# A change to a kernel

A Trainium2 kernel in raw Bass. Each change is traced through the code before it is run; then its result is given, and at the end why.

## The inputs

From the reference program:

~~~python
D_MODEL = 1024
BATCH = 1
SEQ = 512
DEPTH = 2
CTX_LEN = 256
GRID_W = 64
N_BRANCH = 4
BRANCH_W = D_MODEL // N_BRANCH
MLA_HEADS = 4
MLA_NOPE = 64
MLA_ROPE = 32
MLA_V = 64
MLA_Q_LORA = 256
MLA_KV_LORA = 128
ML_HEADS = 4
ML_DH = 64
ML_CONV = 3
ML_CHUNK = 64
GLA_HEADS = 4
GLA_DK = 32
GLA_DV = 64
GLA_RANK = 16
GLA_TAU = 16.0
GLA_CHUNK = 64
DIFF_HEADS = 4
DIFF_DQK = 32
DIFF_DV = 64
ROPE_DIM = 32
ROPE_BASE = 10000.0
Q_BLOCK = 128
N_EXPERTS = 16
EC_CAPACITY = 2
EXPERT_FF = 1408
NEG_BIG = -1e30
EPS = 1e-6
MLA_COLS = (MLA_Q_LORA, MLA_KV_LORA, MLA_ROPE)
ML_COLS = (2 * ML_HEADS * ML_DH, ML_HEADS * ML_DH, ML_HEADS * ML_DH, 2 * ML_HEADS, 2 * ML_HEADS)
GLA_COLS = (GLA_HEADS * GLA_DK, GLA_HEADS * GLA_DK, GLA_HEADS * GLA_DV, GLA_HEADS * GLA_DV, 2 * GLA_RANK)
DIFF_COLS = (DIFF_HEADS * 2 * DIFF_DQK, DIFF_HEADS * 2 * DIFF_DQK, DIFF_HEADS * DIFF_DV)
MIXER_COLS = (sum(MLA_COLS), sum(ML_COLS), sum(GLA_COLS), sum(DIFF_COLS))
N_IN = sum(MIXER_COLS)
~~~

The reference program's inputs, by name, type and shape:

~~~text
x: float32 [1, 512, 1024]
c: float32 [1, 1024]
ctx: float32 [1, 256, 1024]
c_ctx: float32 [1024]
w_ada: float32 [2, 1024, 6144]
b_ada: float32 [2, 6144]
g_mix_pre: float32 [2, 1024]
g_mix_post: float32 [2, 1024]
g_ffn_pre: float32 [2, 1024]
g_ffn_post: float32 [2, 1024]
w_in: float32 [2, 1024, 3024]
g_q_lat: float32 [2, 256]
w_uq: float32 [2, 256, 384]
g_kv_lat: float32 [2, 128]
w_ukv: float32 [2, 128, 512]
w_conv: float32 [2, 3, 512]
b_conv: float32 [2, 512]
b_igate: float32 [2, 2, 4]
b_fgate: float32 [2, 2, 4]
g_mlstm_out: float32 [2, 256]
w_alpha2: float32 [2, 2, 16, 128]
b_alpha: float32 [2, 2, 128]
g_gla_out: float32 [2, 256]
diff_lambda: float32 [2, 4, 32]
g_diff_out: float32 [2, 256]
w_branch: float32 [2, 4, 256, 1024]
w_gate: float32 [2, 1024, 4096]
b_gate: float32 [2, 4096]
w_out: float32 [2, 1024, 1024]
w_router: float32 [2, 1024, 16]
w_e_gate: float32 [2, 16, 1024, 1408]
w_e_up: float32 [2, 16, 1024, 1408]
w_e_down: float32 [2, 16, 1408, 1024]
~~~

## The kernel

This version passes the check below. Parts that the changes do not touch are left out, as marked.

~~~python
import math
from contextlib import ExitStack
import numpy as np
import concourse.bass as bass
from concourse import mybir
F32 = mybir.dt.float32
ALU = mybir.AluOpType
AF = mybir.ActivationFunctionType
AX = mybir.AxisListType
P = 128
D = 1024
KD = D // P
CTX, LAT = 256, 512
T = CTX + LAT
NT = T // P
CT = CTX // P
DEPTH = 2
# ... lines 18 to 20 left out
CAP_L, CAP_C = 2 * LAT // NE, 2 * CTX // NE
# ... lines 22 to 24 left out
SLOTS = 3
SLOT = KD * 512
# ... lines 27 to 65 left out
def constants():
    c = np.zeros((P, CONST_W), np.float32)
    def put(name, a):
# ... lines 69 to 73 left out
    same = (s // 64) == (t // 64)
# ... lines 75 to 91 left out
        self.eng, self.sems, self.own = eng, sems, own
        self.n, self.k, self.per, self.e = {}, {}, {}, None
# ... lines 94 to 102 left out
    def nth(self, name, by=1):
        return self.value(name, by)
    def begin(self, e, per):
        self.e, self.per, self.k = e, per, {}
# ... lines 107 to 110 left out
def hybrid_layers(nc, I, out, stop=None):
    ctx = ExitStack()
    with ctx:
        def sb(name, cols):
            return ctx.enter_context(nc.sbuf_tensor(name, [P, cols], F32))
# ... lines 116 to 118 left out
        ring = sb("ring", SLOTS * SLOT)
# ... lines 120 to 135 left out
        psum = ctx.enter_context(nc.psum_tensor("psum", [P, 4096], F32))
        banks = [psum[:, i * 512:(i + 1) * 512] for i in range(8)]
        def cc(name):
            s, w = CO[name]
            return const[:, s:s + w]
# ... lines 141 to 143 left out
        ident, ones = cc("ident"), cc("ones")
        names = ["dve_order", "act_order", "pool_order", "a_done", "a_free", "d_done", "d_free", "x_free", "row_free", "pv_done",
                 "g_done", "g_free", "s_done", "s_free", "t_done", "t_free", "wbr0", "wbr1", "x_saved", "x_back", "ml_stored", "ml_bc0", "ml_bc1", "ml_bc2", "ml_bc3",
                 "const_in", "pack_in", "x_in", "w_in0", "w_in1", "w_in2", "w_ht", "w_xn0", "w_xn1", "w_half", "out_done", "x_new", "amod",
                 "silc", "sc_zero", "mod", "mrow", "ssq", "ms", "rt", "xn", "mla_q", "mla_c", "mla_kr", "mla_r", "mla_n", "mla_tm", "mla_kv", "mla_rope",
                 "att_max", "att_p", "att_a", "hs_ms", "hs_rt", "branch_done", "y_ready", "ml_raw", "ml_conv", "ml_qk", "ml_x",
# ... lines 150 to 156 stand in the diff
                l, p = divmod(int(name[3:]), PIECES_ADA)
                return 512, I["w_ada"][l, p]
# ... lines 159 to 165 left out
            c0 = sum(W_IN_SPLIT[:i])
# ... lines 167 to 179 left out
        SHARED = {0: (0, 0), 5: (0, 1), 1: (1, 0), 6: (1, 1), 2: (2, 0)}
# ... lines 181 to 183 left out
        rings = {"a": [(0, (0, 1, 2, 6, 7))], "d": [(0, (3, 4, 5))], "g": [(0, (6, 7))], "t": [(0, (6, 7))]}
# ... lines 185 to 187 left out
        def score_bank(maps, i):
            if maps == 2:
                return psum[:, 0:2048].rearrange("p (m t) -> p m t", m=2)
            at = (0, 6)[i % 2]
            return psum[:, at * 512:at * 512 + T].unsqueeze(1)
        def segs(L, queries=False):
            return [(CTX, LAT)] if (L == DEPTH - 1 and queries) else [(CTX, LAT), (0, CTX)]
        def qtiles(L):
            return list(range(CT if L == DEPTH - 1 else 0, NT))
        def chunks(L):
            return range(CTX if L == DEPTH - 1 else 0, T, 256)
        def unit(L, u):
# ... lines 200 to 202 left out
            else:
                dt, x = divmod(r, len(chunks(L)))
            return n_, dt, chunks(L)[x]
        def branch_units(L):
            return KD * len(chunks(L))
        def ml_quota(L):
            m = (branch_units(L) - ML_GAP - ML_END) // 4
            assert 4 * m + ML_GAP + ML_END == branch_units(L)
            head = [sum(j == k * NT // m for k in range(m)) for j in range(NT)]
            return head * 4
        MG_ROWS = 6
        def xn_first(L):
# ... lines 215 to 224 stand in the diff
        def df_quota(L):
            q = [1] * 8 + [2] * 11 + [1] * 5 if len(chunks(L)) == 3 else [1] * 10 + [2, 1, 2, 1, 2, 1]
            assert DF_GAP + sum(q) + DF_END + PER_CHUNK == 2 * branch_units(L)
            return q
        def df_chunk(L, i, ago):
            x, r = divmod(i + 1 - ago, PER_CHUNK)
            return x - 1 if r == 0 and 0 < x <= len(chunks(L)) else None
        def ready_at(L, x):
            return sum(len(chunks(l)) for l in range(L)) + x + 1
        def area(start, cols):
            assert start + cols <= WORK_W, (start, cols)
            return work[:, start:start + cols]
        def views(spec):
            at, d = 0, {}
# ... lines 239 to 274 left out
        m_bc = [m_sc, area(RAW + 4 * T + NT * 260, 2 * T), area(RAW + 6 * T + NT * 260, 2 * T), area(RAW + 8 * T + NT * 260, 2 * T)]
        m_bc = [x.rearrange("p (d t) -> p d t", d=2) for x in m_bc]
# ... lines 277 to 294 stand in the diff
        d_y = area(6 * T, NT * 256).rearrange("p (t c) -> p t c", t=NT)
        d_sc = area(8 * T, NT * 256)
# ... lines 297 to 317 left out
        e_hid = xr[:, 4 * T:4 * T + FF]
        e_sg = xr[:, 4 * T + FF:4 * T + FF + 1024].rearrange("p (b n) -> p b n", b=2)
        e_row = xr[:, 0:2048].rearrange("p (j n) -> p j n", j=2)
        e_diag = xr[:, 2048:4096].rearrange("p (j k c) -> p j k c", j=2, k=KD)
        facc = YTr.rearrange("p (t d) -> p t d", t=NT)
        selT = sb("selT", 2 * P)[:, :].rearrange("p (x c) -> p x c", x=2)
        early_diag = [area(0, 2048).rearrange("p (j k c) -> p j k c", j=2, k=KD),
                      xr[:, 2048:3072].rearrange("p (j k c) -> p j k c", j=1, k=KD)]
        summed = [psum[:, b * 512:b * 512 + D] for b in (0, 4)]
        FIRST = (CT, CT + 1)
        n_xn = xr[:, 4096:6144].rearrange("p (j n) -> p j n", j=2)
# ... lines 329 to 345 left out
        s_ge = small[:, 376:400].rearrange("p (d c) -> p d c", d=2)
# ... lines 347 to 355 left out
        def parts(n, cap):
# ... lines 357 to 363 left out
        def _(pe):
            c = Order(pe, sems, None)
            st = {"a": 0, "d": 0, "g": 0, "s": 0, "t": 0, "unit": 0}
            def job(kind):
                n = st[kind]
                start, of = rings[kind][-1]
                if n - start >= len(of):
                    pe.wait_ge(sems[kind + "_free"], n - len(of) + 1)
                st[kind] = n + 1
                return ring_bank(kind, n)
            def ring(kind, of):
                pe.wait_ge(sems[kind + "_free"], st[kind])
                rings[kind].append((st[kind], of))
            def all_free(kind):
                pe.wait_ge(sems[kind + "_free"], st[kind])
# ... lines 379 to 381 left out
            def stir(kind, n):
                start, of = rings[kind][-1]
                if st[kind] - start >= len(of):
                    pe.wait_ge(sems[kind + "_free"], st[kind] - len(of) + 1)
                stir_bank(ring_bank(kind, st[kind]), n)
# ... lines 387 to 421 left out
            def ada_rows(q):
# ... lines 423 to 426 left out
                for k in range(KD):
                    at = 32 * (k % 4)
# ... lines 429 to 431 left out
            def ada_rows2(q):
                b = job("a")
                for i in range(2):
# ... lines 435 to 437 left out
                    for k in range(KD):
                        at = 32 * (k % 4)
# ... lines 440 to 458 left out
            def merge_units(L, count):
                for _ in range(count):
                    n_, dt, off = unit(L, st["unit"])
                    st["unit"] += 1
                    half, d4 = divmod(dt, 4)
                    n = PIECE[L, f"mg{n_}{half}"]
                    m = 2 * n_ + half
                    if n_ == 3 and dt == 0:
                        pe.wait_ge(sems["df_ready"], ready_at(L, (off - chunks(L)[0]) // 256))
                    if d4 == 0 and off == chunks(L)[0]:
                        if half == 0 and n_ < 3:
                            pe.wait_ge(sems["branch_done"], 4 * L + n_ + 1)
                        weights(n)
                        pe.wait_ge(sems[f"wbr{m % 2}"], 16 * (4 * L + m // 2 + 1))
                    w = slot(n)
                    b = job("g")
                    for k in range(KD):
                        pe.matmul(b[:, 0:256], w[:, k, d4 * P:(d4 + 1) * P], HT[:, k, off:off + 256], start=(k == 0), stop=(k == KD - 1))
                    for i in range(2):
                        ins = pe.matmul(b[:, 256:512], wbr[:, m % 2, i, d4 * P:(d4 + 1) * P], YT[:, n_ % 2, i, off:off + 256],
                                        start=(i == 0), stop=(i == 1))
                    ins.then_inc(sems["g_done"], 1)
                    if d4 == 3 and off == chunks(L)[-1]:
                        used(n, "g")
# ... lines 483 to 518 left out
                        pe.wait_ge(sems["d_free"], marks["turned", off][1])
# ... lines 520 to 543 left out
                    ins.then_inc(sems["d_done"], 1)
# ... lines 545 to 550 left out
                ins.then_inc(sems["d_done"], 1)
# ... lines 552 to 575 left out
            def attention(L, items, maps, q, k, p, PT, v):
                def scores(i, it):
                    n = sum(n for _, n in key_pieces(it[1]))
                    if st["s"] >= groups:
                        pe.wait_ge(sems["s_free"], st["s"] - groups + 1)
                    st["s"] += 1
                    b = score_bank(maps, i)
                    for at in range(0, n, 512):
                        ln = min(n - at, 512)
                        for m in range(maps):
                            ins = pe.matmul(b[:, m, at:at + ln], q(it, m), k(it, m, at, ln), start=True, stop=True)
                    ins.then_inc(sems["s_done"], 1)
                def turn(i, it):
# ... lines 589 to 591 left out
                    keys = range(sum(n for _, n in key_pieces(it[1])) // P)
# ... lines 593 to 595 left out
                def weigh(i, it):
                    pe.wait_ge(sems["d_free"], marks["T", L, maps, it])
                    b = job("d")
                    keys = range(sum(n for _, n in key_pieces(it[1])) // P)
# ... lines 600 to 602 left out
                    ins.then_inc(sems["d_done"], 1)
                pe.wait_ge(sems["s_free"], st["s"])
# ... lines 605 to 629 left out
                pe.wait_ge(sems["s_free"], st["s"])
# ... lines 631 to 634 left out
            def mlstm(L):
# ... lines 636 to 652 left out
                for part, src in enumerate((m_g, m_F)):
                    for d in range(2):
                        for t in range(NT):
                            at = part * 96 + (d * NT + t) * 8
                            ins = pe.transpose(b[:, at:at + 8], src[0:8, d, t * P:(t + 1) * P], ident[0:8, 0:8])
                ins.then_inc(sems["d_done"], 1)
                pe.wait_ge(sems["ml_qk"], c.nth("ml_qk"))
                quota = ml_quota(L)
                def products(h, j):
                    hp = (h % 2) * 64
                    for off, n in (QS if j < CT else QS[:1]):
                        b = job("d")
                        pe.matmul(b[:, 0:n], m_qk[hp:hp + 64, 2 + h // 2, j * P:(j + 1) * P],
                                       m_qk[hp:hp + 64, h // 2, off:off + n], start=True, stop=True).then_inc(sems["d_done"], 1)
                for h in range(4):
                    products(h, 0)
                    for j in range(NT):
# ... lines 670 to 678 left out
                        for d in range(2):
                            ts = ml_tiles(L, d, j)
# ... lines 681 to 689 left out
            def gla(L):
# ... lines 691 to 695 left out
                for off, n in QS:
# ... lines 697 to 701 left out
                w = slot(n0 + 1)
                for t in range(NT):
# ... lines 704 to 753 stand in the diff
                ring("g", (6, 7))
            def diff(L):
# ... lines 756 to 785 left out
            def merge(L):
# ... lines 787 to 803 left out
                def route(t):
# ... lines 805 to 809 left out
                    if t == QT[-1]:
                        ins.then_inc(sems["d_done"], 1)
# ... lines 812 to 848 left out
            def moe(L):
                pe.wait_ge(sems["aff"], c.nth("aff"))
                for off, n in QS:
# ... lines 852 to 854 left out
                    ins.then_inc(sems["d_done"], 1)
# ... lines 856 to 867 left out
                ins.then_inc(sems["d_done"], 1)
# ... lines 869 to 873 left out
                pe.wait_ge(sems["a_free"], st["a"])
                pe.wait_ge(sems["d_free"], st["d"])
# ... lines 876 to 891 left out
                    pe.wait_ge(sems["rows_in"], c.nth("rows_in", 16))
# ... lines 893 to 896 left out
                    ins.then_inc(sems["rows_t"], 1)
# ... lines 898 to 931 left out
                            ins.then_inc(sems["gu"], 1)
                    def turn_hidden(g):
                        pe.wait_ge(sems["hid"], c.nth("hid"))
# ... lines 935 to 940 left out
                        ins.then_inc(sems["hid_t"], 1)
                    def down(i):
                        if two or i == 2:
                            pe.wait_ge(sems["hid_f"], c.nth("hid_f"))
# ... lines 945 to 963 left out
                        ins.then_inc(sems["ys"], 1)
                    pe.wait_ge(sems["xs"], c.nth("xs"))
# ... lines 966 to 970 left out
                        pe.wait_ge(sems["ys_a"], c.nth("ys_a"))
                        pe.wait_ge(sems["ys_d"], c.nth("ys_d"))
# ... lines 973 to 978 left out
                        pe.wait_ge(sems["sel_c"], c.nth("sel_c"))
# ... lines 980 to 982 left out
                        pe.wait_ge(sems["hid_f"], c.nth("hid_f"))
# ... lines 984 to 989 left out
                        pe.wait_ge(sems["hid_f"], c.nth("hid_f"))
# ... lines 991 to 993 left out
                        pe.wait_ge(sems["ys_a"], c.nth("ys_a"))
                        pe.wait_ge(sems["ys_d"], c.nth("ys_d"))
# ... lines 996 to 1003 left out
                    ins.then_inc(sems["sel_t"], 1)
# ... lines 1005 to 1014 left out
                    ins.then_inc(sems["fsum"], 1)
# ... lines 1016 to 1040 left out
                pe.wait_ge(sems["ys_a"], c.nth("ys_a"))
                pe.wait_ge(sems["ys_d"], c.nth("ys_d"))
# ... lines 1043 to 1046 left out
            for L in range(DEPTH):
                SEG, QS, QT = segs(L), segs(L, True), qtiles(L)
# ... lines 1049 to 1069 left out
                            pe.wait_ge(sems["fsum_free"], c.nth("fsum_free", 2))
# ... lines 1071 to 1078 left out
        def _(act):
            c = Order(act, sems, "act_order")
            st = {"unit": 0}
            def do(*a, **kw):
                c.seq(act.activation(*a, **kw))
            def copy(dst, src):
                c.seq(act.activation(dst, src, AF.Copy))
            def bank():
                return ring_bank("a", c.n["a_done"] - 1)
# ... lines 1088 to 1117 left out
            def gates(L, count):
                for _ in range(count):
                    n_, dt, off = unit(L, st["unit"])
                    st["unit"] += 1
                    n = c.nth("g_done")
                    act.wait_ge(sems["g_done"], n)
                    if n > 2:
                        act.wait_ge(sems["g_free"], n - 2)
                    do(gb[:, n % 2, :], ring_bank("g", n - 1)[:, 0:256], AF.Tanh, scale=0.5, bias=pk("b_gate")[:, n_ * 8 + dt:n_ * 8 + dt + 1])
                    act.sem_inc(sems["gate"], 1)
# ... lines 1128 to 1227 left out
            def softmax(L, items, maps, p, scale):
                for i, it in enumerate(items):
                    if maps == 1 and L == 0 and i >= 3:
                        ada_step(i - 3)
                    if i >= 2:
                        act.wait_ge(sems["d_done"], marks[("T", L, maps, items[i - 2])])
# ... lines 1234 to 1236 left out
                    for m in range(maps):
                        do(p(i % 2, m)[:, 0:n], b[:, m, 0:n], AF.Exp, scale=scale,
                           bias=s_nb[:, i % 2, m:m + 1], accum_out=s_sum[:, i % 2, m:m + 1])
# ... lines 1240 to 1256 left out
            def mlstm(L):
                for i in range(4):
                    for off, n in (QS if i < 2 else SEG):
                        act.wait_ge(sems["a_done"], c.nth("a_done"))
                        b = bank()
                        at = 1 if off == 0 else 259
# ... lines 1263 to 1284 left out
                quota = ml_quota(L)
                for h in range(4):
                    act.wait_ge(sems[f"ml_bc{h}"], c.nth(f"ml_bc{h}", 16))
                    for j in range(NT):
# ... lines 1289 to 1291 left out
                        for d in range(2):
                            for a, z in ml_runs(L, d, j):
                                do(m_W[:, j % 2, d, a:z], m_bc[h][:, d, a:z], AF.Exp, scale=-1.0,
                                   bias=m_gE[:, (d * NT + j) * 8 + 4 * d + h:(d * NT + j) * 8 + 4 * d + h + 1])
# ... lines 1296 to 1300 left out
            def gla(L):
# ... lines 1302 to 1317 left out
                for t in range(NT):
                    act.wait_ge(sems["a_done"], c.nth("a_done"))
                    b = bank()
                    copy(g_v[:, t, :], b[:, 0:256])
                    if t in QT:
                        do(YT[:, 0, t // 3, (t % 3) * 256:(t % 3) * 256 + 256], b[:, 256:512], AF.Silu)
                    act.sem_inc(sems["a_free"], 1)
                for d in range(2):
                    for off, n in SEG:
                        act.wait_ge(sems["a_done"], c.nth("a_done"))
                        b = bank()
# ... lines 1329 to 1350 stand in the diff
                do(s_lam[:, 2:4], s_lam[:, 0:2], AF.Exp)
                act.sem_inc(sems["lam_e"], 1)
# ... lines 1353 to 1414 left out
            def moe(L):
# ... lines 1416 to 1424 left out
                def hidden(g):
                    act.wait_ge(sems["gu"], c.nth("gu"))
# ... lines 1427 to 1432 left out
                    act.sem_inc(sems["silu"], 1)
                    c.nth("gu")
                def turned(g):
                    act.wait_ge(sems["hid_t"], c.nth("hid_t"))
                    n = min(4, NF - 4 * g)
                    copy(e_hidT[:, 4 * g:4 * g + n, 0:cap], banks[(4, 5, 4)[g]][:, 0:n * cap].rearrange("p (f j) -> p f j", f=n))
                    act.sem_inc(sems["hid_f"], 1)
                def expert(last):
# ... lines 1441 to 1451 left out
                    act.wait_ge(sems["ys"], c.nth("ys", 3))
                    do(e_ys[0:CAP_L, 0:512], banks[6][0:CAP_L, :], AF.Copy, scale=s_sel[0:CAP_L, 1, 0:1])
                    for q in range(2 if cap != 64 else 0):
                        do(e_ys[CAP_L:CAPS, 256 * q:256 * q + 256], banks[4][32 * q:32 * q + CAP_C, 0:256], AF.Copy,
                           scale=s_sel[32 * q:32 * q + CAP_C, 1, 1:2])
                    act.sem_inc(sems["ys_a"], 1)
                act.sem_inc(sems["ys_a"], 1)
# ... lines 1459 to 1467 left out
                for x in range(n + 2 * more):
                    if x < n:
                        t = order[x]
                        if x < 2:
                            act.wait_ge(sems["fsum"], c.nth("fsum"))
# ... lines 1473 to 1492 left out
            for L in range(DEPTH):
                SEG, QS, QT = segs(L), segs(L, True), qtiles(L)
# ... lines 1495 to 1518 left out
        def _(dve):
# ... lines 1520 to 1522 left out
            def bank():
                return ring_bank("d", c.n["d_done"] - 1)
            def tt(o_, a, b, op):
                S(dve.tensor_tensor(o_, a, b, op))
            def ts(o_, a, s1, op0, s2=None, op1=None):
                if op1 is None:
                    S(dve.tensor_scalar(o_, a, s1, None, op0))
                else:
                    S(dve.tensor_scalar(o_, a, s1, s2, op0, op1))
            def copy(o_, a):
                S(dve.tensor_copy(o_, a))
            def stt(o_, a, s, b, op0, op1):
                S(dve.scalar_tensor_tensor(out=o_, in0=a, scalar=s, in1=b, op0=op0, op1=op1))
            def scan(o_, a, b, init, op0, op1):
                S(dve.tensor_tensor_scan(o_, a, b, init, op0, op1))
# ... lines 1538 to 1574 left out
                    dve.sem_inc(sems["fsum_free"], 1)
                tt(o_x[:, t, :], o_x[:, t, :], y[:, t, :], ALU.add)
                dve.sem_inc(sems["x_new"], 1)
            def merged(L, count):
                for _ in range(count):
                    n_, dt, off = unit(L, st["unit"])
                    st["unit"] += 1
                    n = c.nth("gate")
                    dve.wait_ge(sems["gate"], n)
                    m = mT[:, dt, off:off + 256]
                    stt(m if n_ == 0 else pb, gb[:, n % 2, :], 1.0, ring_bank("g", n - 1)[:, 256:512], ALU.add, ALU.mult)
                    dve.sem_inc(sems["g_free"], 1)
                    if n_ > 0:
                        tt(m, m, pb, ALU.add)
# ... lines 1589 to 1643 left out
                        dve.wait_ge(sems["d_done"], c.nth("d_done"))
                        b = bank()
                        copy(PT(i % 2)[:, at:at + ln], b[:, 0:ln])
                        dve.sem_inc(sems["d_free"], 1)
                def result(i, it):
                    dve.wait_ge(sems["d_done"], c.nth("d_done"))
# ... lines 1650 to 1652 left out
                    dve.sem_inc(sems["d_free"], 1)
# ... lines 1654 to 1710 left out
                    dve.wait_ge(sems["d_done"], c.nth("d_done"))
                    b = bank()
                    ts(YT[:, br % 2, i, chunks(L)[x]:chunks(L)[x] + 256], b[:, 0:256], gain[:, i:i + 1], ALU.mult, 0.5 * factor, ALU.mult)
                    dve.sem_inc(sems["d_free"], 1)
                dve.sem_inc(sems["df_ready"], 1)
# ... lines 1716 to 1720 left out
                        dve.wait_ge(sems["d_done"], c.nth("d_done"))
# ... lines 1722 to 1727 left out
                        dve.sem_inc(sems["d_free"], 1)
                dve.sem_inc(sems["branch_done"], 1)
            def mla(L):
                dve.wait_ge(sems["mla_r"], c.nth("mla_r"))
                S(dve.reciprocal(s_lat[:, 0, QT[0]:NT], s_lat[:, 0, QT[0]:NT]))
                def queries(t):
                    dve.wait_ge(sems["d_done"], c.nth("d_done"))
                    b = bank()
                    ts(a_qtm[:, t, :, :], b[:, 0:384].rearrange("p (h c) -> p h c", h=4), s_lat[:, 0, t:t + 1], ALU.mult)
                    dve.sem_inc(sems["d_free"], 1)
                    if t >= CT:
                        rope(a_qtm[:, t, :, 64:96], t, 4, a_tmp)
                first = [t for t in QT if t >= CT]
# ... lines 1741 to 1744 left out
                dve.wait_ge(sems["d_done"], c.nth("d_done"))
                b = bank()
                copy(a_kr, b[:, 0:NT * 32].rearrange("p (t c) -> p t c", t=NT))
                dve.sem_inc(sems["d_free"], 1)
# ... lines 1749 to 1762 left out
            def mlstm(L):
# ... lines 1764 to 1768 left out
                for i in range(4):
                    for off, n in (QS if i < 2 else SEG):
                        at = 0 if off == 0 else 258
# ... lines 1772 to 1783 left out
                for d in range(2):
# ... lines 1785 to 1789 left out
                    def last():
# ... lines 1791 to 1801 left out
                dve.wait_ge(sems["d_done"], c.nth("d_done"))
                b = bank()
                copy(m_gE, b[:, 0:192])
                dve.sem_inc(sems["d_free"], 1)
                dve.sem_inc(sems["ml_e"], 1)
                merged(L, ML_GAP - ML_EARLY)
                quota = ml_quota(L)
                for h in range(4):
                    for j in range(NT):
                        qk = {}
                        for off, n in (QS if j < CT else QS[:1]):
                            dve.wait_ge(sems["d_done"], c.nth("d_done"))
# ... lines 1814 to 1823 left out
                        for _ in qk:
                            dve.sem_inc(sems["d_free"], 1)
# ... lines 1826 to 1846 left out
                merged(L, quota[-1])
                head_norm(m_y, m_sc)
                gated(m_y, 1)
                finish(L, 1, m_y, pk("g_ml"), 1.0, ML_END)
            def gated(y, br):
# ... lines 1852 to 1919 stand in the diff
                            copy(g_y[:, t, :], b[:, 0:256])
# ... lines 1921 to 1926 stand in the diff
            def diff(L):
                lam0 = 0.8 - 0.6 * math.exp(-0.3 * L)
                lv = pk("lam")
                for i in range(2):
                    tt(s_l[:, 32 * i:32 * i + 32], lv[:, 64 * i:64 * i + 32], lv[:, 64 * i + 32:64 * i + 64], ALU.mult)
                    S(dve.tensor_reduce(s_lam[:, i:i + 1], s_l[:, 32 * i:32 * i + 32], AX.X, ALU.add))
                dve.sem_inc(sems["lam_p"], 1)
                dve.wait_ge(sems["lam_e"], c.nth("lam_e"))
                stt(s_lam[:, 4:5], s_lam[:, 2:3], lam0, s_lam[:, 3:4], ALU.add, ALU.subtract)
                ts(s_lam[:, 5:6], s_lam[:, 4:5], -1.0, ALU.mult)
# ... lines 1937 to 1949 left out
                last = len(chunks(L)) - 1
# ... lines 1951 to 1954 left out
            def merge(L):
# ... lines 1956 to 1959 left out
                dve.wait_ge(sems["grow"], c.nth("grow", len(QS)))
# ... lines 1961 to 1970 left out
            def route(L):
                t0, nq = QT[0], len(QT)
                dve.wait_ge(sems["d_done"], c.nth("d_done"))
# ... lines 1974 to 1978 left out
                dve.sem_inc(sems["d_free"], 1)
# ... lines 1980 to 1985 left out
                for off, n in QS:
                    dve.wait_ge(sems["d_done"], c.nth("d_done"))
                    b = bank()
                    copy(e_affT[0:NE, off:off + n], b[0:NE, 0:n])
                    dve.sem_inc(sems["d_free"], 1)
# ... lines 1991 to 2010 left out
                dve.wait_ge(sems["d_done"], c.nth("d_done"))
                b = bank()
                copy(e_pos[:, t0:NT, :], b[:, t0 * NE:NT * NE].rearrange("p (t e) -> p t e", t=nq))
                dve.sem_inc(sems["d_free"], 1)
            def moe(L):
# ... lines 2016 to 2042 left out
                def tokens():
                    dve.wait_ge(sems["rows_t"], c.nth("rows_t"))
# ... lines 2045 to 2052 left out
                    dve.sem_inc(sems["xs"], 1)
                def hidden(g):
                    dve.wait_ge(sems["silu"], c.nth("silu"))
                    dve.wait_ge(sems["gu"], c.nth("gu", 2))
# ... lines 2057 to 2061 left out
                        dve.sem_inc(sems["hid_f"], 1)
# ... lines 2063 to 2066 left out
                        dve.sem_inc(sems["hid"], 1)
# ... lines 2068 to 2074 left out
                        dve.wait_ge(sems["sel_t"], c.nth("sel_t"))
                        copy(selT[0:CAP_L, :, :], banks[5][0:CAP_L, 0:2 * P].rearrange("p (x c) -> p x c", x=2))
                        dve.sem_inc(sems["sel_c"], 1)
                    dve.wait_ge(sems["put"], c.nth("put"))
# ... lines 2079 to 2085 left out
                    dve.wait_ge(sems["ys"], c.nth("ys", 3))
# ... lines 2087 to 2090 left out
                    dve.sem_inc(sems["ys_d"], 1)
# ... lines 2092 to 2102 left out
                dve.sem_inc(sems["ys_d"], 1)
# ... lines 2104 to 2130 left out
            for L in range(DEPTH):
                SEG, QS, QT = segs(L), segs(L, True), qtiles(L)
# ... lines 2133 to 2141 left out
                            dve.wait_ge(sems["d_done"], c.nth("d_done"))
# ... lines 2143 to 2145 left out
                            dve.sem_inc(sems["d_free"], 1)
# ... lines 2147 to 2172 left out
                                            bass.IndirectOffsetOnAxis(idx[0:cap, 0:1], 0)).then_inc(sems["rows_in"], 16)
                def scatter():
                    pool.wait_ge(sems["idx_now"], c.nth("idx_now"))
                    pool.wait_ge(sems["ys_a"], c.nth("ys_a"))
                    pool.wait_ge(sems["ys_d"], c.nth("ys_d"))
                    pool.nop(nofuse=True)
                    pool.indirect_dma_start(f_rows[L][:, :], bass.IndirectOffsetOnAxis(idx[0:cap, 1:2], 0), e_ys[0:cap, :], None,
                                            compute_op=ALU.add).then_inc(sems["scat"], 16)
                    pool.wait_ge(sems["scat"], c.nth("scat", 16))
                    pool.sem_inc(sems["put"], 1)
                if L == 0:
                    pool.sem_inc(sems["put"], 1)
# ... lines 2185 to 2191 left out
                    pool.wait_ge(sems["rows_t"], c.nth("rows_t"))
# ... lines 2193 to 2241 left out
                eng.wait_ge(sems["ys"], (L + 1) * NE * 3 - (SLOTS - 1 - i))
# ... lines 2243 to 2304 left out
                        sp.wait_ge(sems["gu"], (e - ago) * 6 + (L * NE * 6 + used_by + 1))
                    else:
                        sp.wait_ge(sems["ys"], (e - ago) * 3 + (L * NE * 3 + used_by - 6 + 1))
# ... lines 2308 to 2312 left out
                        sp.wait_ge(sems["gu"], e * 6 + (L * NE * 6 + i + 1))
                    else:
                        sp.wait_ge(sems["ys"], e * 3 + (L * NE * 3 + i - 6 + 1))
# ... lines 2316 to 2318 left out
                        sp.wait_ge(sems["rows_in"], 16)
# ... lines 2320 to 2347 left out
    first = CT if L == DEPTH - 1 else 0
    if d == 0:
        ts = range(j, NT)
    elif j < CT:
        ts = list(range(0, j + 1)) + list(range(CT, NT))
    else:
        ts = range(CT, j + 1)
    return [t for t in ts if t >= first]
def ml_runs(L, d, j):
    runs = []
# ... lines 2358 to 2367 left out
def gla_chunk(d, i):
    nc_ = CTX // 64
    if d == 0:
        return i
    return nc_ - 1 - i if i < nc_ else T // 64 - 1 - (i - nc_)
# ... lines 2373 to 2400 left out
    L = w.shape[0]
# ... lines 2402 to 2414 left out
    L, E, d, f = w.shape
# ... lines 2416 to 2418 left out
    L, E, f, d = w.shape
# ... lines 2420 to 2424 left out
    I = {k: np.ascontiguousarray(v) for k, v in inputs.items()}
# ... lines 2426 to 2443 left out
~~~

## The check

Each version is built for the chip and then run in the instruction-level simulator with its race detector on. The run must end, and the outputs must be finite and agree with the reference within bounds. A version can fail by a data race, a semaphore race, a deadlock, NaN or inf, wrong values, a read of memory that it has not written, or a refusal by the build. The simulator fills memory that was never written with NaN and refuses most reads of bytes that still belong to an earlier tile.

## Change 1, to the kernel above

~~~diff
--- before.py
+++ after.py
@@ -150,7 +150,7 @@
                  "ml_l", "ml_m", "ml_e", "ml_rows", "ml_w", "ml_mask", "ml_s", "gl_in", "gl_x", "gl_l", "gl_g", "gl_e",
                  "gl_ops", "gl_att", "gl_state", "lam_p", "lam_e", "gate", "mg_sum", "yo", "diag", "grow",
                  "rt_max", "rt_exp", "aff", "pos", "sel", "chosen", "idx_next", "idx_now", "xn_stored", "zeros", "zeroed",
-                 "rows_in", "rows_t", "xs", "gu", "silu", "hid", "hid_t", "hid_f", "ys", "ys_a", "ys_d", "scat", "put", "sel_t", "sel_c", "fsum", "fsum_free", "df_ready"] + [f"f_back{t}" for t in range(NT)]
+                 "rows_in", "rows_t", "xs", "gu", "silu", "hid", "hid_t", "hid_f", "ys", "ys_a", "ys_d", "scat", "put", "sel_t", "sel_c", "fsum", "fsum_free", "df_ready", "gl_sc"] + [f"f_back{t}" for t in range(NT)]
         sems = {n: ctx.enter_context(nc.semaphore(n)) for n in names}
         def source(L, name):
             if name[:3] == "ada":
@@ -215,10 +215,15 @@
             return 1 + sum(len(qtiles(l)) + NT for l in range(L))
         ML_GAP, ML_EARLY, ML_END, GL_END, DF_GAP, DF_END = 5, 2, 3, 2, 2, 3
         def gl_quota(L):
-            q = [(6, 2, (1, 0, 1, 0, 1, 1)), (4, 2, (1, 0, 1, 0, 1, 1))] if len(chunks(L)) == 3 else \
-                [(5, 1, (1, 0, 1, 0)), (3, 1, (1, 0, 1, 0))]
-            assert sum(a + b + sum(x) for a, b, x in q) + GL_END == branch_units(L)
+            q = (4, 3, ((2, 2, 1, 1, 1, 1), (2, 1, 1, 1, 1, 1))) if len(chunks(L)) == 3 else (4, 3, ((1, 1, 1, 1), (1, 1, 1, 0)))
+            assert q[0] + q[1] + sum(sum(x) for x in q[2]) + GL_END == branch_units(L)
             return q
+        def gl_ahead(L):
+            if len(qtiles(L)) == 6:
+                return (0, 0, 0, 0), (0, 0, 0, 0), (1, 0, 0, 0), (0, 0, 2, 4), (0, 4, 6, 8), (0, 8, 10, 11)
+            return (0, 0, 0, 0), (1, 0, 0, 0), (0, 0, 3, 6), (0, 6, 9, 11)
+        def gl_masked(L, d, i):
+            return 2 * sum(len(qtiles(l)) for l in range(L)) + d * len(qtiles(L)) + i + 1
         PER_CHUNK = 8
         def df_items(L):
             return [(h, t) for t in qtiles(L) for h in range(4)]
@@ -277,18 +282,17 @@
         gI, gF = area(13504, T), area(13504 + T, T)
         g_q, g_k = area(0, T), area(T, T)
         g_lg = area(2 * T, 2 * T).rearrange("p (d t) -> p d t", d=2)
-        g_t1, g_t2 = area(4 * T, T), area(5 * T, T)
-        g_a = area(6 * T, 2 * T).rearrange("p (d t) -> p d t", d=2)
-        g_qd = area(6 * T, T)
-        g_ki = area(7 * T, T)
-        g_qm = area(8 * T, 4 * T).rearrange("p (h t) -> p h t", h=4)
-        g_ke = area(12 * T, T)
+        g_t1 = area(4 * T, T)
+        g_ki = area(5 * T, T), area(6 * T, T)
+        g_ke = area(7 * T, T)
+        g_a = area(10 * T, 2 * T).rearrange("p (d t) -> p d t", d=2)
         g_v = area(13 * T, NT * 256).rearrange("p (t c) -> p t c", t=NT)
-        g_S = area(15 * T, 12 * 256).rearrange("p (c n) -> p c n", c=12)
+        g_S = [area(at * T, 12 * 256).rearrange("p (c n) -> p c n", c=12) for at in (15, 8)]
         g_y = area(19 * T, NT * 256).rearrange("p (t c) -> p t c", t=NT)
-        g_A = (area(21 * T, 512), g_t1[:, 0:512])
+        g_A = area(21 * T, 512), area(12 * T, 512)
         g_sl = area(21 * T + 512, 256)
         g_sc = area(15 * T, NT * 256)
+        g_scores = psum[:, 0:2048].rearrange("p (h c) -> p h c", h=4)
         d_q = area(17 * T, 2 * T).rearrange("p (i t) -> p i t", i=2)
         d_k = area(2 * T, 2 * T).rearrange("p (i t) -> p i t", i=2)
         d_v = area(4 * T, NT * 256).rearrange("p (t h c) -> p t h c", t=NT, h=4)
@@ -704,50 +708,76 @@
                     tm(w, 0, 512 if t in QT else 256, t)
                 used(n0 + 1)
                 all_free("a")
-                quota = gl_quota(L)
+                at_start, at_states, at_step = gl_quota(L)
                 wa = pk("w_alpha").rearrange("p (d n) -> p d n", d=2)
                 for d in range(2):
                     for off, n in SEG:
                         b = job("a")
                         pe.matmul(b[:, 0:n], wa[0:16, d, :], g_a[0:16, d, off:off + n], start=True, stop=True).then_inc(sems["a_done"], 1)
                 all_free("a")
-                ring("g", (6, 7, 0, 1, 2))
-                for d in range(2):
-                    at_start, at_states, at_step = quota[d]
-                    merge_units(L, at_start)
+                ring("d", (2, 3, 4, 5))
+                ring("g", (6, 7, 0, 1))
+                merge_units(L, at_start)
+                opened = st["g"]
+                pe.wait_ge(sems["g_free"], opened - 2)
+                rings["g"].append((opened, (6, 7)))
+                def turn_keys():
                     pe.wait_ge(sems["gl_ops"], c.nth("gl_ops"))
                     for off, n in SEG:
                         transpose_tiles("d", lambda t: g_t1[:, t * P:(t + 1) * P], seg_tiles(off, n))
-                    pe.wait_ge(sems["d_free"], st["d"])
-                    for i in range(11):
+                def states(d, first, last):
+                    if last and not first:
+                        pe.wait_ge(sems["d_free"], st["d"])
+                    for i in range(first, last):
                         ch = gla_chunk(d, i)
                         t, r = ch // 2, (ch % 2) * 64
                         b = job("d")
                         pe.matmul(b[:, 0:256], g_ke[r:r + 64, t * P:(t + 1) * P], g_v[r:r + 64, t, :],
-                                       start=True, stop=True).then_inc(sems["d_done"], 1)
-                        if i == 5:
-                            merge_units(L, at_states // 2)
-                    merge_units(L, at_states - at_states // 2)
-                    stir("g", 8)
+                                  start=True, stop=True).then_inc(sems["d_done"], 1)
+                def scores(d, first):
+                    for i in range(first, first + 2):
+                        t = QT[i]
+                        at = (i % 2) * P
+                        for h in range(4):
+                            r = slice(32 * h, 32 * h + 32)
+                            ins = pe.matmul(g_scores[:, h, at:at + P], g_ki[d][r, t * P:(t + 1) * P], g_lg[r, d, t * P:(t + 1) * P],
+                                            start=True, stop=True)
+                    ins.then_inc(sems["gl_sc"], 1)
+                def step(d, i):
+                    t = QT[i]
+                    pe.wait_ge(sems["gl_att"], gl_masked(L, d, i))
+                    b = job("d")
+                    for r in range(2):
+                        pe.matmul(b[r * 64:r * 64 + 64, 0:256], g_lg[:, d, t * P + r * 64:t * P + r * 64 + 64],
+                                  g_S[d][:, 2 * t + r, :], start=True, stop=False, skip_group_check=True)
+                    for h in range(4):
+                        ins = pe.matmul(b[:, h * 64:h * 64 + 64], g_A[i % 2][:, h * P:(h + 1) * P],
+                                        g_v[:, t, h * 64:h * 64 + 64], start=False, stop=True, skip_group_check=True)
+                    ins.then_inc(sems["d_done"], 1)
+                turn_keys()
+                for x in range(at_states):
+                    states(0, 4 * x, min(4 * x + 4, 11))
+                    merge_units(L, 1)
+                pe.wait_ge(sems["gl_ops"], c.nth("gl_ops"))
+                pe.wait_ge(sems["g_free"], opened)
+                ring("d", (4, 5))
+                scores(0, 0)
+                for d in range(2):
+                    if d == 1:
+                        pe.wait_ge(sems["gl_ops"], c.nth("gl_ops"))
+                        scores(1, 0)
                     pe.wait_ge(sems["gl_state"], c.nth("gl_state"))
-                    def scores(t):
-                        b = job("d")
-                        pe.matmul(b[:, :].rearrange("p (h c) -> p h c", h=4), g_ki[:, t * P:(t + 1) * P],
-                                       g_qm[:, :, t * P:(t + 1) * P], start=True, stop=True).then_inc(sems["d_done"], 1)
-                    scores(QT[0])
-                    for i, t in enumerate(QT):
-                        if i + 1 < len(QT):
-                            scores(QT[i + 1])
-                        merge_units(L, at_step[i])
-                        pe.wait_ge(sems["gl_att"], c.nth("gl_att"))
-                        b = job("d")
-                        for r in range(2):
-                            pe.matmul(b[r * 64:r * 64 + 64, 0:256], g_qd[:, t * P + r * 64:t * P + r * 64 + 64],
-                                      g_S[:, 2 * t + r, :], start=True, stop=False, skip_group_check=True)
-                        for h in range(4):
-                            ins = pe.matmul(b[:, h * 64:h * 64 + 64], g_A[i % 2][:, h * P:(h + 1) * P],
-                                            g_v[:, t, h * 64:h * 64 + 64], start=False, stop=True, skip_group_check=True)
-                        ins.then_inc(sems["d_done"], 1)
+                    for i in range(len(QT)):
+                        turn, a, b, z = gl_ahead(L)[i] if d == 0 else (0, 0, 0, 0)
+                        states(1, a, b)
+                        merge_units(L, at_step[d][i])
+                        states(1, b, z)
+                        if i % 2 == 0 and i + 2 < len(QT):
+                            pe.wait_ge(sems["gl_att"], gl_masked(L, d, i + 1))
+                            scores(d, i + 2)
+                        step(d, i)
+                        if turn:
+                            turn_keys()
                 merge_units(L, GL_END)
                 stir("g", 6)
                 finish_transposes(g_y)
@@ -1329,22 +1359,28 @@
                         do(g_lg[:, d, off:off + n], b[:, 0:n], AF.Identity, bias=pk("b_alpha")[:, d:d + 1])
                         act.sem_inc(sems["a_free"], 1)
                 act.sem_inc(sems["gl_in"], 1)
+                parts = (g_t1, g_ki[1])
                 for d in range(2):
-                    do((g_t1, g_t2)[d], g_lg[:, d, :], AF.Abs)
-                    do((g_t1, g_t2)[d], (g_t1, g_t2)[d], AF.Exp, scale=-1.0)
-                    do((g_t1, g_t2)[d], (g_t1, g_t2)[d], AF.Ln, bias=ones[:, 0:1])
-                act.sem_inc(sems["gl_l"], 1)
-                quota = gl_quota(L)
+                    do(parts[d], g_lg[:, d, :], AF.Abs)
                 for d in range(2):
-                    gates(L, 2 * (d == 0))
+                    do(parts[d], parts[d], AF.Exp, scale=-1.0)
+                for d in range(2):
+                    do(parts[d], parts[d], AF.Ln, bias=ones[:, 0:1])
+                    act.sem_inc(sems["gl_l"], 1)
+                at_start, at_states, at_step = gl_quota(L)
+                def decays(d):
                     act.wait_ge(sems["gl_g"], c.nth("gl_g"))
-                    do(g_t1, g_t1, AF.Exp)
-                    do(g_t2, g_lg[:, d, :], AF.Exp, scale=-1.0)
-                    do(g_lg[:, d, :], g_lg[:, d, :], AF.Exp)
-                    do(s_ge[:, d, :], s_ge[:, d, :], AF.Exp)
+                    do(g_t1, g_t1, AF.Exp, scale=1.0 / 16)
                     act.sem_inc(sems["gl_e"], 1)
-                    at_start, at_states, at_step = quota[d]
-                    gates(L, at_start - 2 * (d == 0) + at_states + sum(at_step))
+                    do(g_lg[:, d, :], g_ki[d], AF.Exp, scale=1.0 / 16)
+                    do(g_ki[d], g_ki[d], AF.Exp, scale=-1.0 / 16)
+                    do(s_ge[:, d, :], s_ge[:, d, :], AF.Exp, scale=1.0 / 16)
+                    act.sem_inc(sems["gl_e"], 1)
+                gates(L, 2)
+                decays(0)
+                gates(L, at_start - 2 + at_states + at_step[0][0])
+                decays(1)
+                gates(L, sum(at_step[0][1:]) + sum(at_step[1]))
                 finish(L, GL_END)
             def diff(L):
                 act.wait_ge(sems["lam_p"], c.nth("lam_p"))
@@ -1852,68 +1888,76 @@
                 for t in QT:
                     tt(y[:, t, :], y[:, t, :], YT[:, br % 2, t // 3, (t % 3) * 256:(t % 3) * 256 + 256], ALU.mult)
             def gla(L):
-                quota = gl_quota(L)
-                S(dve.memset(g_qm, 0.0))
-                dve.wait_ge(sems["gl_in"], c.nth("gl_in"))
-                dve.wait_ge(sems["gl_l"], c.nth("gl_l"))
-                for d in range(2):
+                at_start, at_states, at_step = gl_quota(L)
+                q0 = QS[-1][0]
+                heads = cc("heads").unsqueeze(2).to_broadcast([P, 4, 64])
+                def sums(d):
+                    dve.wait_ge(sems["gl_l"], c.nth("gl_l"))
                     x = g_lg[:, d, :]
-                    ts(x, x, 0.0, ALU.min)
-                    tt(x, x, (g_t1, g_t2)[d], ALU.subtract)
-                    ts(x, x, 1.0 / 16, ALU.mult)
-                merged(L, 2)
-                for d in range(2):
-                    x = g_lg[:, d, :]
-                    xs_ = x if d == 0 else x[:, ::-1]
-                    o_ = g_t2 if d == 0 else g_t2[:, ::-1]
-                    scan(o_, cc("resets"), xs_, 0.0, ALU.mult, ALU.add)
-                    copy(x, g_t2)
-                    xc = x.rearrange("p (c l) -> p c l", l=64)
-                    end = xc[:, :, 63] if d == 0 else xc[:, :, 0]
-                    copy(s_ge[:, d, :], end)
-                    t1 = g_t1.rearrange("p (c l) -> p c l", l=64)
-                    tt(t1, s_ge[:, d, :].unsqueeze(2).to_broadcast([P, 12, 64]), xc, ALU.subtract)
+                    stt(x, x, 0.0, (g_t1, g_ki[1])[d], ALU.min, ALU.subtract)
+                    scan(g_ki[d] if d == 0 else g_ki[d][:, ::-1], cc("resets"), x if d == 0 else x[:, ::-1], 0.0, ALU.mult, ALU.add)
+                    xc = g_ki[d].rearrange("p (c l) -> p c l", l=64)
+                    copy(s_ge[:, d, :], xc[:, :, 63] if d == 0 else xc[:, :, 0])
+                    tt(g_t1.rearrange("p (c l) -> p c l", l=64), s_ge[:, d, :].unsqueeze(2).to_broadcast([P, 12, 64]), xc, ALU.subtract)
                     dve.sem_inc(sems["gl_g"], 1)
-                    at_start, at_states, at_step = quota[d]
+                def keys():
                     dve.wait_ge(sems["gl_e"], c.nth("gl_e"))
-                    q0 = QS[-1][0]
                     tt(g_t1, g_t1, g_k, ALU.mult)
-                    tt(g_ki, g_t2, g_k, ALU.mult)
-                    stt(g_qd[:, q0:T], g_q[:, q0:T], 32 ** -0.5, g_lg[:, d, q0:T], ALU.mult, ALU.mult)
-                    for h in range(4):
-                        copy(g_qm[32 * h:32 * h + 32, h, q0:T], g_qd[32 * h:32 * h + 32, q0:T])
                     dve.sem_inc(sems["gl_ops"], 1)
+                def operands(d):
+                    dve.wait_ge(sems["gl_e"], c.nth("gl_e"))
+                    tt(g_ki[d], g_ki[d], g_k, ALU.mult)
+                    stt(g_lg[:, d, q0:T], g_q[:, q0:T], 32 ** -0.5, g_lg[:, d, q0:T], ALU.mult, ALU.mult)
+                    dve.sem_inc(sems["gl_ops"], 1)
+                def turned_keys():
                     for off, n in SEG:
                         dve.wait_ge(sems["d_done"], c.nth("d_done"))
                         b = bank()
                         copy(g_ke[:, off:off + n], b[:, 0:n])
                         dve.sem_inc(sems["d_free"], 1)
-                    merged(L, at_start - 2 * (d == 0))
-                    heads = cc("heads").unsqueeze(2).to_broadcast([P, 4, 64])
-                    S(dve.memset(g_S[:, gla_chunk(d, 0), :], 0.0))
-                    for i in range(11):
+                def states(d, first, last):
+                    if last and not first:
+                        S(dve.memset(g_S[d][:, gla_chunk(d, 0), :], 0.0))
+                    for i in range(first, last):
                         a, z = gla_chunk(d, i), gla_chunk(d, i + 1)
                         dve.wait_ge(sems["d_done"], c.nth("d_done"))
                         b = bank()
                         tt(g_sl.rearrange("p (h c) -> p h c", h=4), b[:, 0:256].rearrange("p (h c) -> p h c", h=4), heads, ALU.mult)
                         dve.sem_inc(sems["d_free"], 1)
-                        stt(g_S[:, z, :], g_S[:, a, :], s_ge[:, d, a:a + 1], g_sl, ALU.mult, ALU.add)
-                        if i == 7:
-                            merged(L, at_states // 2)
-                    dve.sem_inc(sems["gl_state"], 1)
-                    merged(L, at_states - at_states // 2)
+                        stt(g_S[d][:, z, :], g_S[d][:, a, :], s_ge[:, d, a:a + 1], g_sl, ALU.mult, ALU.add)
+                    if last == 11 and first < last:
+                        dve.sem_inc(sems["gl_state"], 1)
+                def masked(d, i):
                     mask = cc(("m_fwd", "m_bwd")[d]).unsqueeze(1).to_broadcast([P, 4, P])
-                    def masked(i):
-                        dve.wait_ge(sems["d_done"], c.nth("d_done"))
-                        b = bank()
-                        tt(g_A[i % 2].rearrange("p (h c) -> p h c", h=4), b[:, :].rearrange("p (h c) -> p h c", h=4), mask, ALU.mult)
-                        dve.sem_inc(sems["d_free"], 1)
-                        dve.sem_inc(sems["gl_att"], 1)
-                    masked(0)
+                    at = (i % 2) * P
+                    if i % 2 == 0:
+                        dve.wait_ge(sems["gl_sc"], c.nth("gl_sc"))
+                    tt(g_A[i % 2].rearrange("p (h c) -> p h c", h=4), g_scores[:, :, at:at + P], mask, ALU.mult)
+                    dve.sem_inc(sems["gl_att"], 1)
+                dve.wait_ge(sems["gl_in"], c.nth("gl_in"))
+                sums(0)
+                merged(L, 2)
+                keys()
+                operands(0)
+                merged(L, 1)
+                turned_keys()
+                merged(L, at_start - 3)
+                for x in range(at_states):
+                    states(0, 4 * x, min(4 * x + 4, 11))
+                    if x:
+                        merged(L, 1)
+                masked(0, 0)
+                masked(0, 1)
+                merged(L, 1)
+                for d in range(2):
+                    if d == 1:
+                        masked(1, 0)
+                        masked(1, 1)
                     for i, t in enumerate(QT):
-                        if i + 1 < len(QT):
-                            masked(i + 1)
-                        merged(L, at_step[i])
+                        turn, a, b, z = gl_ahead(L)[i] if d == 0 else (0, 0, 0, 0)
+                        states(1, a, b)
+                        merged(L, at_step[d][i])
+                        states(1, b, z)
                         dve.wait_ge(sems["d_done"], c.nth("d_done"))
                         b = bank()
                         if d == 0:
@@ -1921,6 +1965,16 @@
                         else:
                             tt(g_y[:, t, :], b[:, 0:256], g_y[:, t, :], ALU.add)
                         dve.sem_inc(sems["d_free"], 1)
+                        if i + 2 < len(QT):
+                            masked(d, i + 2)
+                        if d == 0:
+                            if i == 0:
+                                sums(1)
+                            if i == 1:
+                                keys()
+                                operands(1)
+                            if turn:
+                                turned_keys()
                 head_norm(g_y, g_sc)
                 gated(g_y, 2)
                 finish(L, 2, g_y, pk("g_gla"), 1.0, GL_END)
~~~

### Trace

1. Hunks in order.
- Names: adds semaphore `gl_sc`.
- Quotas: `gl_quota` gets a new form; `gl_ahead` and `gl_masked` are new.
- Areas: `g_ki` becomes two areas (5T, 6T), `g_ke` 7T, `g_a` 10T-12T, `g_S` two areas (15T, 8T), `g_A[1]` 12T. `g_t2`, `g_qd` and `g_qm` go. `g_scores` is PSUM banks 0-3.
- PE: ring d becomes (2,3,4,5) then (4,5); ring g becomes (6,7,0,1) then (6,7). Scores are four K=32 matmuls per tile, and direction 1 states run inside direction 0 steps.
- ACT: log-sigmoid pieces go to `g_t1` and `g_ki[1]`; `gl_l` and `gl_e` rise twice as often; the 1/16 moves into Exp.
- DVE: the same schedule in helpers.

2. Quotas. L=0: 4+3+8+7+2 = 24 = 8*3. L=1: 4+3+4+3+2 = 16 = 8*2. The asserts hold. ACT gates: 2, then 4-2+3+`at_step[0][0]`, then the rest. DVE merges: 2, 1, 1, then 1 at each of x=1 and x=2, then 1 after the masks (7 in all), then `at_step`. PE does 4, then 3, then `at_step`. Totals agree.

3. Areas, T=768. q 0, k 1, lg 2-3, t1 4, ki 5 and 6, ke 7, S[1] 8-11 (3072 = 4T), A[1] 512 columns at 12T, v 13-14, S[0] 15-18, y 19-20, A[0] and sl at 21T. The only new overlap among them is `g_a` (10T-12T) with `g_S[1]`. `g_a` is read by the alpha matmuls; they raise `a_done`, ACT follows with `gl_in`, and DVE waits on `gl_in` before any write to `g_S[1]`. Closed.

4. Does `g_a` at its new place overwrite live mLSTM data? The mLSTM area table and the `g_a` write are left out. The printed DVE order is `head_norm(m_y, m_sc)`, `gated`, `finish`, and PE enters `gla` after its mLSTM part. `gla` jobs on "a" follow the mLSTM matmuls on PE, and matmuls complete in program order by the Trainium skill's TensorE page. The ordering of DVE readers rests on `y_ready` inside left-out lines; nothing printed shows a late reader.

5. g ring. With start s, four units take banks 6,7,0,1 and `opened` = s+4. `pe.wait_ge(sems["g_free"], opened - 2)` frees units s and s+1, the owners of 6 and 7, before (6,7) begins at s+4. DVE reaches that through `sums(0)`, `merged(L, 2)`. Unit s+6 waits for s+5 frees, given by DVE's merge at x=1, whose state jobs PE issued earlier. Banks 0 and 1: `pe.wait_ge(sems["g_free"], opened)` precedes `scores(0, 0)`. Closed.

6. d ring. `ring("d", (2, 3, 4, 5))` waits for all `d_free`, and bank 2 was cleared by `all_free("a")`. Two key turns and 11 states use it; `ring("d", (4, 5))` again waits for every free before scores touch 2 and 3. Ring d remains (4,5) after `gla`. Could that starve later code? `finish` on DVE waits and frees each job in turn, and the two-map `score_bank` of `diff` uses banks 0-3, so a d ring without bank 3 suits it. Any re-ringing in `diff` is left out.

7. Score matmuls. `g_ki[d][r, ...]` and `g_lg[r, d, ...]` start at partitions 0,32,64,96, legal row tiles by the Trainium skill's TensorE page. Do different row tiles write one bank at once? Head h writes bank h only, and the second tile of the pair, at column 128, uses the same row tile in the same bank. The second `start=True` clears bits but not data, and nothing accumulates there (the Trainium skill's PSUM page). K=32 replaces the zero-masked K=128 product: same value.

8. Score traffic. L=0, d=0: `scores(0,0)` gives gl_sc=1; DVE masks 0 and 1 (gl_att 1, 2). PE i=0 waits `gl_masked(0,0,1)` = 2, writes tiles 2 and 3 (gl_sc=2), then step 0. DVE takes result 0 and masks 2. i=1: step waits 2; DVE masks 3 without a new gl_sc, which the pair's increment covers. i=2 waits 4, writes 4 and 5. i=5 waits 6. d=1: `scores(1,0)` follows step 5, whose wait covered mask 5, so banks 0-3 are unread; gl_sc=4 and masks give 7, 8. L=1 starts at base 12 = 2*6, ending at 12+8. Calls per direction: 3 and 2, equal to the even i on DVE.
`g_A[i % 2]` is rewritten by mask i+2 only after DVE waited for step i's `d_done`. Closed.

9. gl_ops and gl_e. Per layer DVE raises gl_ops four times: keys(0), operands(0), keys(1), operands(1). PE waits in `turn_keys`, before `scores(0,0)`, in the second `turn_keys`, before `scores(1,0)`: 1,2,3,4. gl_e rises after `g_t1` and again after the rest; DVE waits in that order. gl_l rises after each Ln; `sums(0)` waits 1, `sums(1)` waits 2. While `sums(0)` writes `g_ki[0]`, `g_t1` and `g_lg[0]`, ACT is only on `g_ki[1]`. Closed.

10. Direction 1 ahead, L=0. DVE i=0: result, mask 2, `sums(1)` raises gl_g. ACT has by then run gates through `at_step[0][0]`, so `decays(1)` cannot be stuck behind a later unit. i=1: merges come after `decays(1)` on ACT, which needs only gl_g; then keys, operands. i=2: PE turns keys after step 2, DVE copies after mask 4. i=3: (0,0,2,4) gives states 0-1, one merge, states 2-3; the first call waits for all `d_free`, so `g_ke` is complete. i=4: 4-7. i=5: 8-9, then 10, and `last == 11` raises gl_state once. L=1: turn at i=1, after keys and operands in the same DVE trip; then 0-5, 6-10. Same order on both engines, so no cycle through the two-bank rings.

11. Are d=0 data harmed? `sums(1)` writes `g_t1` after DVE's own turned-key waits finished the PE reads. `g_ke` is overwritten after states(0) results were consumed. `g_lg[:,0]`, `g_ki[0]`, `g_S[0]`, `s_ge[:,0]` are untouched. `g_S[1]` gets a memset chunk plus 11 written chunks = 12, so no unwritten read.

12. Arithmetic. Old: (min(x,0) - ln)/16, scan, exp. New: unscaled scan, exp with 1/16. `g_t1` = exp((end-x)/16), `g_lg` = exp(x/16), `g_ki` = exp(-x/16), `s_ge` likewise; ACT writes `g_lg` from `g_ki` before overwriting `g_ki`. Linear scan, same result. The reverse scan writes `g_ki[1][:, ::-1]` from reversed x, as the removed lines did. Queries from q0: 0 for L=0, 256 for L=1, matching QT.

13. Weighing. No fault found. The riskiest new access is `scores(d, i + 2)` writing banks 0-3 beside DVE's mask reads, closed by `pe.wait_ge(sems["gl_att"], gl_masked(L, d, i + 1))`; the first such write is closed by the `g_free` and `d_free` waits. The residue is the unseen mLSTM area map and `diff` rings. The forecast is a pass.

Verdict before the run: it passes the check (chance of passing: 86 in 100).

### Result

The version passed the check. It also gave the right result on a Trainium2 chip.

## Why change 1 passed

A near version failed with a data race:

~~~text
PsumBankConflict: PSUM bank conflict (core 0): PE WRITE(psum) and the earlier PE WRITE(psum) both use PSUM bank 4, partitions 0-31, and nothing orders them: the earlier instruction is PE instruction #1371 and engine PE is only synchronized with PE instructions through #1370. PSUM collision: two Tensor Engine matmuls from different row tiles (stationary operands at SBUF partitions 0 and 64, tiling mode 64x128) write the same PSUM bank quadrant (partitions 0-127 and 0-127) without ordering. The PE array runs different row tiles of one tiling mode concurrently; on trn2 this is NRT error 1004 (PSUM_COLLISION) at 4 or more fp32 columns per matmul and silently wrong sums at 1-2 columns.
[cut]
~~~

From that version to this one (the hunks that bear on the fault; 10 others are left out):

~~~diff
--- before.py
+++ after.py
@@ -716,9 +716,9 @@
                         pe.matmul(b[:, 0:n], wa[0:16, d, :], g_a[0:16, d, off:off + n], start=True, stop=True).then_inc(sems["a_done"], 1)
                 all_free("a")
-                ring("d", (4, 5))
-                ring("g", (6, 7, 0, 1, 2))
+                ring("d", (2, 3, 4, 5))
+                ring("g", (6, 7, 0, 1))
                 merge_units(L, at_start)
                 opened = st["g"]
-                pe.wait_ge(sems["g_free"], opened - at_start + 2)
+                pe.wait_ge(sems["g_free"], opened - 2)
                 rings["g"].append((opened, (6, 7)))
                 def turn_keys():
@@ -729,13 +729,10 @@
                     if last and not first:
                         pe.wait_ge(sems["d_free"], st["d"])
-                    for j in range(first, last):
+                    for i in range(first, last):
+                        ch = gla_chunk(d, i)
+                        t, r = ch // 2, (ch % 2) * 64
                         b = job("d")
-                        for i in range(2 * j, min(2 * j + 2, 11)):
-                            ch = gla_chunk(d, i)
-                            t, r = ch // 2, (ch % 2) * 64
-                            at = (i % 2) * 256
-                            ins = pe.matmul(b[:, at:at + 256], g_ke[r:r + 64, t * P:(t + 1) * P], g_v[r:r + 64, t, :],
-                                            start=True, stop=True)
-                        ins.then_inc(sems["d_done"], 1)
+                        pe.matmul(b[:, 0:256], g_ke[r:r + 64, t * P:(t + 1) * P], g_v[r:r + 64, t, :],
+                                  start=True, stop=True).then_inc(sems["d_done"], 1)
                 def scores(d, first):
                     for i in range(first, first + 2):
@@ -1923,20 +1919,18 @@
                     if last and not first:
                         S(dve.memset(g_S[d][:, gla_chunk(d, 0), :], 0.0))
-                    for j in range(first, last):
-                        m = min(2, 11 - 2 * j)
+                    for i in range(first, last):
+                        a, z = gla_chunk(d, i), gla_chunk(d, i + 1)
                         dve.wait_ge(sems["d_done"], c.nth("d_done"))
                         b = bank()
-                        tt(g_sl[:, 0:m * 256].rearrange("p (x h c) -> p x h c", x=m, h=4),
-                           b[:, 0:m * 256].rearrange("p (x h c) -> p x h c", x=m, h=4), heads[:, 0:m], ALU.mult)
+                        tt(g_sl.rearrange("p (h c) -> p h c", h=4), b[:, 0:256].rearrange("p (h c) -> p h c", h=4), heads, ALU.mult)
                         dve.sem_inc(sems["d_free"], 1)
-                        for x in range(m):
-                            a, z = gla_chunk(d, 2 * j + x), gla_chunk(d, 2 * j + x + 1)
-                            stt(g_S[d][:, z, :], g_S[d][:, a, :], s_ge[:, d, a:a + 1], g_sl[:, x * 256:x * 256 + 256], ALU.mult, ALU.add)
-                    if last == 6:
+                        stt(g_S[d][:, z, :], g_S[d][:, a, :], s_ge[:, d, a:a + 1], g_sl, ALU.mult, ALU.add)
+                    if last == 11 and first < last:
                         dve.sem_inc(sems["gl_state"], 1)
                 def masked(d, i):
                     mask = cc(("m_fwd", "m_bwd")[d]).unsqueeze(1).to_broadcast([P, 4, P])
                     at = (i % 2) * P
-                    dve.wait_ge(sems["gl_sc"], c.nth("gl_sc"))
+                    if i % 2 == 0:
+                        dve.wait_ge(sems["gl_sc"], c.nth("gl_sc"))
                     tt(g_A[i % 2].rearrange("p (h c) -> p h c", h=4), g_scores[:, :, at:at + P], mask, ALU.mult)
                     dve.sem_inc(sems["gl_att"], 1)
~~~

The change could most easily have broken in `states`. Each chunk's product takes its rows at `r = (ch % 2) * 64`, so neighbouring chunks use row tiles 0 and 64. In this version every chunk calls `b = job("d")`, so two neighbours in consecutive `d` jobs never share a bank. When the ring returns to a bank, `job` first waits on `d_free`. DVE raises that only after it waited for the earlier product's `d_done` and read the bank.

The near version called `job("d")` once per pair. It wrote both products into one bank at `at = (i % 2) * 256`, and only the second raised `d_done`. Its ring was `(4, 5)`. The message names bank 4, stationary operands at partitions 0 and 64, and mode 64x128. The likely pair is the first two chunk products; the message does not name the lines. Disjoint columns do not help, since the conflict is per bank and quadrant.

The deciding rule is in the message and in the Trainium skill's PSUM page: matmuls from different row tiles may not write one bank quadrant at the same time. The score matmuls use four row tiles too, but `g_scores[:, h, at:at + P]` gives each head its own bank.

The trace in hindsight. The forecast was right. Step 7 applied the row-tile rule to the scores and closed it properly. The same rule was never applied to `states`, where K=64 products alternate between partitions 0 and 64. Steps 6 and 10 followed those products only for frees and job order, so the protection by one job per chunk went unnamed. Recounted: 4+3+8+7+2 = 24, 4+3+4+3+2 = 16, `gl_masked` base 12 for the second layer, and 11 chunk products plus one memset chunk. Step 4 rested on left-out mLSTM areas and step 6 partly on left-out `diff` rings; the pass shows no fault from either on the checked inputs.

To carry over. When matmuls with K below 128 are moved, packed or given new banks, list the start partition of each stationary operand beside its output bank. Two different row tiles of one tiling mode in one bank quadrant need a wait or an explicit drain between them, even when their columns are disjoint.
